# A change to a kernel

A Trainium2 kernel in Tile. Each change is traced through the code before it is run; then its result is given, and at the end why.

## The inputs

From the reference program:

~~~python
D_MODEL = 1024
BATCH = 1
SEQ = 512
DEPTH = 2
N_A = DEPTH // 2
N_B = DEPTH - N_A
POOL_WINDOWS = (2, 4, 8, 16)
N_POOL_GROUPS = len(POOL_WINDOWS)
GROUP_CH = D_MODEL // N_POOL_GROUPS
HEAD_DIM = 64
N_Q_HEADS = D_MODEL // HEAD_DIM
N_KV_HEADS = 4
Q_PER_KV = N_Q_HEADS // N_KV_HEADS
WINDOW = 128
BLOCK = 128
ROPE_THETA = 10000.0
ATTN_SCALE = 1.0 / math.sqrt(HEAD_DIM)
NEG_INF = -1e30
D_FF = 2816
CONV_WIDTH = 3
RMS_EPS = 1e-6
N_MIXERS = 2
N_A_LAYERS = (DEPTH + 1) // 2
N_B_LAYERS = DEPTH // 2
NORM_EPS = 1e-5
D_FF_2 = 4 * D_MODEL
N_MOD = 6
S5_WIDTH = D_MODEL
S5_GROUP = 16
S5_GROUPS = S5_WIDTH // S5_GROUP
S5_STATE = 64
S5_CHUNK = 128
S5_DT_MIN = 0.001
S5_DT_MAX = 0.1
M2_D_INNER = 2 * D_MODEL
M2_HEADDIM = 64
M2_HEADS = M2_D_INNER // M2_HEADDIM
M2_GROUPS = 4
M2_HPG = M2_HEADS // M2_GROUPS
M2_STATE = 128
M2_CONV = 4
M2_CHUNK = 128
M2_CONV_DIM = M2_D_INNER + 2 * M2_GROUPS * M2_STATE
M2_IN_DIM = M2_D_INNER + M2_CONV_DIM + M2_HEADS
M2_DT_MIN = 0.001
def setup_inputs(seed=0):
    out = dict(first_inputs(seed))
    for name, value in second_inputs(seed + 1).items():
        if name != "x":
            out[name + "_2"] = value
    return out
def setup_inputs(seed=0):
    import zlib
    import numpy as np
    out = dict(_drawn_inputs(seed))
    spreads = {}
    factors = {'ffn_conv_b': 3.481,
     'norm_mix_g_2': 5.718,
     'norm_mlp_g_2': 3.869,
     's5_lambda_re_2': 64.0,
     's5_lambda_im_2': 64.0,
     's5_log_dt_2': 64.0,
     's5_b_re_2': 64.0,
     's5_b_im_2': 64.0,
     's5_c_re_2': 64.0,
     's5_c_im_2': 64.0,
     's5_b_glu_2': 8.0,
     'm2_conv_b_2': 43.194,
     'm2_d_2': 52.16,
     'm2_norm_g_2': 25.917}
    for name, (base, spread) in spreads.items():
        noise = np.random.default_rng([zlib.crc32(name.encode()), seed]).standard_normal(out[name].shape)
        drawn = base * np.exp(spread * noise) if base else spread * noise
        out[name] = jnp.asarray(drawn.astype(out[name].dtype))
    for name, factor in factors.items():
        out[name] = (out[name] * factor).astype(out[name].dtype)
    return out
~~~

## The kernel

This version passes the check below. Parts that the changes do not touch are left out, as marked.

~~~python
import math
from contextlib import ExitStack
import numpy as np
import concourse.bass as bass
import concourse.tile as tile
from concourse import mybir
from concourse._compat import with_exitstack
from concourse.masks import make_identity
F32 = mybir.dt.float32
F32R = mybir.dt.float32r
I32 = mybir.dt.int32
AF = mybir.ActivationFunctionType
# ... lines 13 to 16 left out
P = 128
# ... lines 18 to 38 left out
def net_kernel(ctx: ExitStack, tc: tile.TileContext, I: dict, out: bass.AP, parts=ALL):
# ... lines 40 to 50 left out
    def nm(s):
        uid[0] += 1
        return f"{s}_{uid[0]}"
# ... lines 54 to 81 left out
    def load_vecs(tiles=None):
        for t0 in range(0, nrow, P):
            if tiles is not None and t0 // P not in tiles:
# ... lines 85 to 121 left out
    def wchunk(src, perm=False, gain=None):
# ... lines 123 to 129 left out
        if gain is not None:
# ... lines 131 to 166 left out
    class Halved:
# ... lines 168 to 172 left out
        def load(self):
            self.ch = [list(chunks(*s[:4], **s[4])) for s in self.srcs]
        def run(self, hf, xh, xl, evac=None):
            if self.ch is None:
                self.load()
            for i, s in enumerate(self.srcs):
                for q in range(s[4].get("ncol", 256) // P):
# ... lines 180 to 184 left out
                    if evac is not None and self.split_ps:
                        evac((i, q), self.ps[key], HALVES[hf])
            if evac is not None and not self.split_ps:
# ... lines 188 to 190 left out
    class Norm:
# ... lines 192 to 209 left out
        def rs(self, span, eps, out=None):
            a, b = span
            nb = (b - a) // P
            accs = list(self.acc.values())
# ... lines 214 to 230 left out
            out = tt("rs") if out is None else out
# ... lines 232 to 241 left out
    class PreNorm:
        def __init__(self, norm, eps, gain=None, modulate=None):
            self.norm, self.eps, self.gain, self.modulate = norm, eps, gain, modulate
            self.h = None
            if modulate is not None:
# ... lines 247 to 251 left out
        def run(self, span):
            if self.h is None:
# ... lines 254 to 256 left out
            for k in range(KD):
                u = tt("u")[:, ts]
                if self.gain is not None:
# ... lines 260 to 263 left out
                if self.modulate is not None:
# ... lines 265 to 442 left out
    def s5_mats(pool, dr, pr, pi, vr, vi, cr, ci, sg, buf):
# ... lines 444 to 452 left out
        for gb in range(8):
# ... lines 454 to 480 left out
            for hf in range(2):
# ... lines 482 to 486 left out
                cp = pool.tile([P, 4, 9, 16], F32, tag="cp", bufs=1, name=nm("cp"))
                tp8 = lambda a: a.unsqueeze(2).broadcast_to([P, 4, 8, 16])
                pw = lambda a: a[:, :, g4].rearrange("p t g -> p g t").unsqueeze(3).broadcast_to([P, 4, 8, 16])
                V.tensor_copy(cp[:, :, 0], cc[:, 0, o4])
                G.tensor_tensor(cp[:, :, 1:], tp8(cc[:, 0, o4]), pw(pr[:, 1:]), ALU.mult)
                G.tensor_tensor(tc_, tp8(cc[:, 1, o4]), pw(pi[:, 1:]), ALU.mult)
                G.tensor_tensor(cp[:, :, 1:], cp[:, :, 1:], tc_, ALU.add)
# ... lines 494 to 497 left out
                A.activation(c4.rearrange("p g h t -> p g t h"), cp[:, :, 1:, :], AF.Copy)
# ... lines 499 to 501 left out
                for g in range(4):
                    T.transpose(pv[:, g * P:(g + 1) * P], vp[:, g].rearrange("p s h -> p (s h)"), ident)
                    T.matmul(pk[:16, g * P:(g + 1) * P], bb[:, 0, 4 * hf + g, :],
                             cp[:, g, :8, :].rearrange("p t h -> p (t h)"), start=True, stop=True)
# ... lines 506 to 542 left out
    bg = [no_bg]
    bgps = [psmm]
    def pool_layer():
        ft, sq, dh, dl, ch = [], Norm(), [], [], []
        def start():
            with tc.tile_pool(name="plf", bufs=1, reuse_waits="tile") as fp:
# ... lines 549 to 559 left out
                for gi in range(4):
# ... lines 561 to 564 left out
                    G.affine_select(own, own, pattern=[[1, P]], compare_op=ALU.is_ge, fill=0.0, base=0,
                                    channel_multiplier=-1)
                    G.affine_select(own, own, pattern=[[-1, P]], compare_op=ALU.is_ge, fill=0.0, base=w - 1,
                                    channel_multiplier=1)
                    G.affine_select(nxt, nxt, pattern=[[-1, P]], compare_op=ALU.is_ge, fill=0.0, base=w - 1 - P,
# ... lines 570 to 572 left out
                    G.affine_select(fst, fst, pattern=[[1, P]], compare_op=ALU.is_ge, fill=0.0, base=0,
                                    channel_multiplier=-1)
                    G.affine_select(fst, fst, pattern=[[-1, P]], compare_op=ALU.is_ge, fill=0.0, base=w - 1,
# ... lines 576 to 594 left out
                        ts = slice(t * P, (t + 1) * P)
                        T.matmul(ps[:, ts], xr[t][k // 4][:, kq], B[:, 2 if t == 0 else 0, :], start=True, stop=t == 0)
                        if t:
                            T.matmul(ps[:, ts], xr[t - 1][k // 4][:, kq], B[:, 1, :], start=False, stop=True)
                    hi, lo = ht("dh"), ht("dl")
                    A.activation(hi, ps, AF.Copy, scale=vc("mix_pre_g", k))
                    V.scalar_tensor_tensor(lo, ps, vc("mix_pre_g", k), f(hi), ALU.mult, ALU.subtract)
                    dh.append(hi)
                    dl.append(lo)
                    pt = psmm()
                    for t in range(4):
                        T.transpose(pt[:, t * P:(t + 1) * P], xt[t][k // 4][:, kq], ident)
                    A.activation(xT[k], pt, AF.Copy)
            wv = I["pool_w"][0].rearrange("g (k p) n -> p (g k) n", p=P)
            for n in range(0, KD, 4):
                ch.append(wchunk(wv[:, n:n + 4, :]))
        def tail_(hf, nxt):
            a, b = HALVES[hf]
            for n in range(KD):
                q = n % 2
                wh, wl = ch[n // 4]
                qs = slice(q * P, (q + 1) * P)
                ps = psmm()
                for k in range(2):
                    kw = (n - q) % 4 + k
                    mm3(ps[:, a:b], wh[:, kw, qs], wl[:, kw, qs], dh[n - q + k][:, a:b], dl[n - q + k][:, a:b],
                        k == 0, k == 1)
                if hf == 0:
                    ft.append(at("f"))
                A.activation(ft[n][:, a:b], ps[:, a:b], AF.Copy, scale=vc("pool_scale", n))
                sq.add(ft[n], (a, b), engs(n))
        return Layer(None, None, None, start, tail_,
                     lambda span, nxt: post_add(ft, sq, "mix_post_g", 0, span, nxt))
    def ffn_layer(l, phases):
        win, wout = I["ffn_w_in"][l], I["ffn_w_out"][l]
        S_ = {"ah": [], "al": [], "ft": [], "sq": Norm()}
        hd = Halved([(win, 0, KD, 0, {}), (win, 0, KD, F1, {})], False)
        j0, j1 = phases[-1]
        tl = Halved([(wout, j0, j1 - j0, 6 * P, {})], True)
        def conv(t, ps, col):
            wv = lambda i: vc("ffn_conv_w", 3 * 44 * l + 44 * i + col)
            A.activation(t, ps, AF.Identity, bias=vc("ffn_conv_b", 44 * l + col), scale=wv(2))
            V.scalar_tensor_tensor(t[:, 1:], ps[:, :S - 1], wv(1), t[:, 1:], ALU.mult, ALU.add)
            V.scalar_tensor_tensor(t[:, 2:], ps[:, :S - 2], wv(0), t[:, 2:], ALU.mult, ALU.add)
        def glu(j, pg, pv):
            tg, tv = tt("tg"), tt("tv")
            conv(tg, pg, j)
            A.activation(tg, tg, AF.Gelu_apprx_tanh)
            conv(tv, pv, JF + j)
            V.tensor_tensor(tv, tv, tg, ALU.mult)
            hi, lo = split(tv, at)
            S_["ah"].append(hi)
            S_["al"].append(lo)
        def head(hf, pre):
            S_["pre"] = pre
            hd.run(hf, pre.hi, pre.lo)
            if hf:
                for q in range(2):
                    glu(q, hd.ps[(0, q, 0)], hd.ps[(1, q, 0)])
        def down(n, ps, span, first, last):
            ts = slice(*span)
            ft = S_["ft"]
            if first:
                ft.append(at("f"))
                A.activation(ft[n], ps, AF.Copy)
            else:
                V.tensor_tensor(ft[n][:, ts], ft[n][:, ts], ps[:, ts], ALU.add)
                if last:
                    S_["sq"].add(ft[n], span, engs(n))
        def body_():
            hh, hl = S_["pre"].hi, S_["pre"].lo
            for ph, (j0, j1) in enumerate(phases):
                for j in range(j0 if ph else 2, j1, 2):
                    pp = [psmm() for _ in range(4)]
                    cg = chunks(win, 0, KD, j * P)
                    cv = chunks(win, 0, KD, F1 + j * P)
                    for _ in range(2):
                        for i, src in enumerate((cg, cv)):
                            ch = next(src)
                            for q in range(2):
# ... lines 675 to 681 stand in the diff
                    bg[0](1)
                if last:
                    S_["h"] = S_["ah"], S_["al"]
                    project(wout, j0, j1 - j0, 0, (0, 6), S_["ah"], S_["al"], evac)
                else:
                    project(wout, j0, j1 - j0, 0, (0, 8), S_["ah"], S_["al"], evac)
                    S_["ah"], S_["al"] = [], []
        def tail_(hf, nxt):
            tl.run(hf, S_["ah"], S_["al"],
                   lambda iq, ps, span: down(6 + iq[1], ps, span, False, True))
        return Layer(lambda nxt: PreNorm(nxt, eps1, gain=("ffn_pre_g", 8 * l)), hd.load, head, body_, tail_,
                     lambda span, nxt: post_add(S_["ft"], S_["sq"], "ffn_post_g", 8 * l, span, nxt))
    def attention_layer(cp, pa):
        S_ = {"ft": [], "sq": Norm()}
        wo = I["w_o"][0]
        hd = Halved([(I["w_kv"], 0, KD, 0, {"gain": ("kv_norm_g", 0)}),
                     (I["w_kv"], 0, KD, 256, {"gain": ("kv_norm_g", 0)})], False)
        tl = Halved([(wo, 6, 2, 4 * P, {}), (wo, 6, 2, 6 * P, {})], True)
        C = {}
        def load():
            fr = cp.tile([1, P], F32, name="fr")
            for i in range(32):
                for r in range(4):
                    G.memset(fr[:, 32 * r + i:32 * r + i + 1], float(ROPE_FREQ[i]))
            sgn = cp.tile([P, 1], F32, name="sgn")
            for r in range(4):
                G.memset(sgn[32 * r:32 * r + 32], 1.0 if r % 2 else -1.0)
            pf = pa.tile([P, 4, 256], F32, tag="sc", name="pf")
            T.matmul(pf[:, 0, :P], fr, ones[0:1, :], start=True, stop=True)
            frc = cp.tile([P, 1], F32, name="frc")
            V.tensor_copy(frc, pf[:, 0, 0:1])
            posi = tt("posi", I32)
            nc.sync.dma_start(posi, I["positions"].broadcast_to([P, S]))
            cos, sin = at("cos"), at("sin")
            ang, kk = tt("ang"), tt("kk")
            V.tensor_copy(ang, posi)
            V.tensor_scalar(ang, ang, frc, None, ALU.mult)
            reduce_angle(ang, kk)
            A.activation(sin, ang, AF.Sin)
            A.activation(cos, ang, AF.Sin, scale=0.5)
            V.tensor_tensor(cos, cos, cos, ALU.mult)
            V.tensor_scalar(cos, cos, -2.0, 1.0, ALU.mult, ALU.add)
            V.tensor_scalar(sin, sin, sgn, None, ALU.mult)
            mask = cp.tile([P, 256], F32, name="mask")
            G.memset(mask, 0.0)
            G.affine_select(mask, mask, pattern=[[-1, 256]], compare_op=ALU.is_ge, fill=-1e30, base=P,
                            channel_multiplier=1)
            G.affine_select(mask, mask, pattern=[[1, 256]], compare_op=ALU.is_gt, fill=-1e30, base=0,
                            channel_multiplier=-1)
            snk = cp.tile([P, 16], F32, name="snk")
            nc.sync.dma_start(snk, I["sinks"].broadcast_to([P, 16]))
            kz = [[at("kz") for e in range(2)] for g in range(4)]
            for g in range(4):
                for e in range(2):
                    G.memset(kz[g][e][64 * (1 - e):64 * (1 - e) + 64], 0.0)
            C.update(cos=cos, sin=sin, mask=mask, snk=snk, kz=kz)
            hd.load()
        def rope(dst, ps):
            qs = tt("qs")
            for r in range(4):
                o = 32 * (r ^ 1)
                A.activation(qs[32 * r:32 * r + 32], ps[o:o + 32], AF.Copy)
            t2 = tt("t2")
            V.tensor_tensor(dst, ps, C["cos"], ALU.mult)
            V.tensor_tensor(t2, qs, C["sin"], ALU.mult)
            V.tensor_tensor(dst, dst, t2, ALU.add)
        def head(hf, pre):
            S_["pre"] = pre
            hd.run(hf, pre.hi, pre.lo)
            if not hf:
                return
            kz = C["kz"]
            for n in range(2):
                kr = tt("kr")
                rope(kr, hd.ps[(0, n, 0)])
                for h in range(2):
                    for e in range(2):
                        A.activation(kz[2 * n + h][e][64 * e:64 * e + 64], kr[64 * h:64 * h + 64], AF.Copy,
                                     scale=0.125)
            vfm = []
            for n in range(2):
                vf = tt("vf")
                A.activation(vf, hd.ps[(1, n, 0)], AF.Copy)
                vfm.append(vf)
            v2 = [at("v2").rearrange("p (h e d) -> p h e d", h=4, e=2) for t in range(4)]
            for t in range(4):
                pt = psmm()
                for n in range(2):
                    T.transpose(pt[:, n * P:(n + 1) * P], vfm[n][:, t * P:(t + 1) * P], ident)
                for e in range(2):
                    V.tensor_copy(v2[t][:, :, e, :], pt[:, :256].rearrange("p (h d) -> p h d", h=4))
            C["v2"] = v2
        def body_():
            hh, hl = S_["pre"].hi, S_["pre"].lo
            qr, oh, ol = {}, [], []
            S_["o"] = oh, ol
            def q_proj(g):
                ps = [psmm(), psmm()]
                for ch in chunks(I["w_q"][0], 0, KD, g * 256, gain=("mix_pre_g", 8)):
                    for q in range(2):
                        mm_chunk(ps[q], ch, q, hh, hl, KD, FULL)
                        yield
                qr[g] = []
                for q in range(2):
                    d = tt("qr")
                    rope(d, ps[q])
                    qr[g].append(d)
            st = {}
            def scores(b):
                g, n = divmod(b, 4)
                k0 = 0 if n else P
                nk = 256 - k0
                sc = pa.tile([P, 4, 256], F32, tag="sc", name=nm("sc"))
# ... lines 795 to 801 stand in the diff
                m, es, rd, su = (sm[:, i, :] for i in range(4))
                V.tensor_reduce(m, s[:, :, k0:], AX.X, ALU.max)
                sk = C["snk"][:, 4 * g:4 * g + 4]
                V.tensor_tensor(m, m, sk, ALU.max)
                V.tensor_tensor(es, sk, m, ALU.subtract)
                V.tensor_scalar(m, m, -1.0, None, ALU.mult)
                for r in range(4):
                    A.activation(s[:, r, k0:], s[:, r, k0:], AF.Exp, bias=m[:, r:r + 1], accum_out=su[:, r:r + 1])
                A.activation(es, es, AF.Exp)
                V.tensor_tensor(rd, su, es, ALU.add)
                V.reciprocal(rd, rd)
                G.tensor_tensor(s[:, :, k0:], s[:, :, k0:], rd.unsqueeze(2).broadcast_to([P, 4, nk]), ALU.mult)
                st[b] = s
            def turn(b):
                g, n = divmod(b, 4)
                s, pts = st[b], []
                for hf in range(0 if n else 1, 2):
                    pt = psmm().rearrange("p (r q) -> p r q", r=4)
                    for r in range(4):
                        T.transpose(pt[:, r, :], s[:, r, hf * P:(hf + 1) * P], ident)
                    pT = tt("pT").rearrange("p (r q) -> p r q", r=4)
                    if hf:
                        A.activation(pT, pt, AF.Copy)
                    else:
                        V.tensor_copy(pT, pt)
                    pts.append((hf, pT))
                st[b] = pts
            def values(b):
                g, n = divmod(b, 4)
                pts = st.pop(b)
                if n == 0:
                    for j in range(2):
                        oh.append(at("oh", F32R))
                        ol.append(at("ol", F32R))
                po = pa.tile([P, 4, P], F32, tag="po", name=nm("po"))
                for i, (hf, pT) in enumerate(pts):
                    T.matmul(po, C["v2"][n - 1 + hf][:, g].rearrange("p e d -> p (e d)"), pT,
                             start=i == 0, stop=i == len(pts) - 1)
                ns = slice(n * P, (n + 1) * P)
                pv = po.rearrange("p (j e) q -> p j e q", e=2)
                for e in range(2):
                    rows = slice(64 * e, 64 * e + 64)
                    for j in range(2):
                        hi, lo = oh[2 * g + j][rows, ns], ol[2 * g + j][rows, ns]
                        A.activation(hi, pv[rows, j, e, :], AF.Copy)
                        V.tensor_tensor(lo, pv[rows, j, e, :], f(hi), ALU.subtract)
            def o_proj(g):
                for n in range(0, KD, 2):
                    ps = [psmm(), psmm()]
                    for ch in chunks(wo, 2 * g, 2, n * P):
                        for q in range(2):
                            mm_chunk(ps[q], ch, q, oh[2 * g:], ol[2 * g:], 2, FULL)
                    for q in range(2):
                        o_evac(n + q, ps[q], FULL, g)
# ... lines 856 to 875 stand in the diff
            while fill:
                filler()
        def o_evac(n, ps, span, g):
            ts = slice(*span)
            ft = S_["ft"]
            if g == 0:
                ft.append(at("f"))
                A.activation(ft[n], ps, AF.Copy)
            else:
                V.tensor_tensor(ft[n][:, ts], ft[n][:, ts], ps[:, ts], ALU.add)
                if g == 3:
                    S_["sq"].add(ft[n], span, engs(n))
        def tail_(hf, nxt):
            oh, ol = S_["o"]
            if hf == 0:
                project(wo, 6, 2, 0, (0, 4), oh[6:], ol[6:], lambda n, ps, span: o_evac(n, ps, span, 3))
            tl.run(hf, oh[6:], ol[6:], lambda iq, ps, span: o_evac(4 + 2 * iq[0] + iq[1], ps, span, 3))
        return Layer(lambda nxt: PreNorm(nxt, eps1), load, head, body_, tail_,
                     lambda span, nxt: post_add(S_["ft"], S_["sq"], "mix_post_g", 8, span, nxt))
    def mlp_layer(i):
        w1, w2 = I["mlp_w1_2"][i], I["mlp_w2_2"][i]
        S_ = {"ah": [], "al": []}
        hd = Halved([(w1, 0, KD, 0, {}), (w1, 0, KD, 256, {})], False)
        tl = Halved([(w2, 3 * KD, KD, 6 * P, {})], True)
        def up(n, ps, span):
            r = tt("r")
            A.activation(r, ps, AF.Relu)
            G.tensor_tensor(r, r, r, ALU.mult)
            hi, lo = split(r, at)
            S_["ah"].append(hi)
            S_["al"].append(lo)
            bg[0](1)
        def head(hf, pre):
            S_["pre"] = pre
            hd.run(hf, pre.hi, pre.lo, None)
            if hf:
                for p_ in range(2):
                    for q in range(2):
                        up(2 * p_ + q, hd.ps[(p_, q, 0)], FULL)
        def down(n, ps, span, nxt=None):
            ts = slice(*span)
            V.scalar_tensor_tensor(xT[n][:, ts], ps[:, ts], md(i, 5, n), xT[n][:, ts], ALU.mult, ALU.add)
            if nxt is not None:
                nxt.add(xT[n], span, engs(n))
            bg[0](1)
        def body_():
            for q in range(4):
                if q:
                    S_["ah"], S_["al"] = [], []
                project(w1, 0, KD, q * 1024, (0 if q else 4, 8), S_["pre"].hi, S_["pre"].lo, up)
                if q < 3:
                    project(w2, q * KD, KD, 0, (0, 8), S_["ah"], S_["al"], down)
        def tail_(hf, nxt):
            if hf == 0:
                project(w2, 3 * KD, KD, 0, (0, 6), S_["ah"], S_["al"], lambda n, ps, span: down(n, ps, span, nxt))
            tl.run(hf, S_["ah"], S_["al"], lambda iq, ps, span: down(6 + iq[1], ps, span, nxt))
        return Layer(lambda nxt: PreNorm(nxt, eps2, modulate=(i, 3, "norm_mlp_g_2")), hd.load, head, body_, tail_,
                     lambda span, nxt: None)
    def s5_layer(dr, pool, pa):
        S_ = {"gh": [None] * KD, "gl": [None] * KD}
        win, wg = I["s5_w_in_2"][0], I["s5_w_glu_2"][0]
        hd = Halved([(win, 0, KD, 0, {"perm": True})], False)
        tl = Halved([(wg, 0, KD, 6 * P, {}), (wg, 0, KD, D + 6 * P, {})], True)
        g3 = lambda a: a.rearrange("p (g c) -> p g c", g=8)
        U, vt, ct, rot, xs = {}, {}, {}, {}, {}
        def tabs(n):
            if n < KD:
                vt[n] = [at("vt") for _ in range(2)]
                for i in range(2):
                    nc.gpsimd.dma_start(vt[n][i], dr["tab"][n][:, 1024 + 512 * i:1536 + 512 * i])
                rot[n] = [at("rot") for _ in range(2)]
                for i in range(2):
                    nc.gpsimd.dma_start(rot[n][i], dr["tab"][n][:, 512 * i:512 * i + 512])
        def ctabs(n):
            if n < KD:
                ct[n] = pool.tile([P, 2, 8, P], F32, tag="ct", bufs=2, name=nm("ct"))
                nc.gpsimd.dma_start(ct[n].rearrange("p i g j -> p (i g j)"), dr["tab"][n][:, 2048:])
        def u_out(n, ps):
            usc = tt("usc")
            A.activation(usc.rearrange("p (s c) -> p s c", s=8), ps.rearrange("p (c s) -> p s c", s=8), AF.Copy)
# ... lines 956 to 964 left out
        def states(n):
            cs, sn = rot.pop(n)
# ... lines 967 to 976 left out
            vt.pop(n)
# ... lines 978 to 990 left out
        def outputs(n):
            py = pa.tile([P, 512], F32, tag="py", bufs=1, name=nm("py"))
# ... lines 993 to 997 left out
            ct.pop(n), U.pop(n), xs.pop(n)
# ... lines 999 to 1032 left out
        def glu(n, pv, pg, span, nxt=None):
# ... lines 1034 to 1038 left out
            if S_["nxt"] is not None:
                S_["nxt"].add(xT[n], span, engs(n))
        def body_():
            hh, hl = S_["pre"].hi, S_["pre"].lo
            ps = {}
            for j in range(2, KD + 4):
                if j < KD:
                    if j % 2 == 0:
                        chs = list(chunks(win, 0, KD, j * P, perm=True))
# ... lines 1048 to 1050 left out
                    u_out(j, ps.pop(j))
                if j == KD:
                    pp = [psmm() for _ in range(4)]
                    c0 = [list(chunks(wg, 0, KD, c)) for c in (0, D)]
# ... lines 1055 to 1066 left out
        def tail_(hf, nxt):
            S_["nxt"] = nxt
            gh, gl = S_["gh"], S_["gl"]
            if hf == 0:
# ... lines 1071 to 1073 left out
                for n in (2, 4):
                    pp = [psmm() for _ in range(4)]
                    cv, cg = chunks(wg, 0, KD, n * P), chunks(wg, 0, KD, D + n * P)
                    for _ in range(2):
                        for i, src in enumerate((cv, cg)):
                            ch = next(src)
# ... lines 1080 to 1083 left out
            if tl.ch is None:
# ... lines 1085 to 1093 left out
    def ssd_layer(pool, dpool, pa):
# ... lines 1095 to 1105 left out
        def load():
            tri = pool.tile([P, P], F32, name="tri")
            G.memset(tri, 0.25)
            G.affine_select(tri, tri, pattern=[[1, P]], compare_op=ALU.is_ge, fill=0.0, base=0,
# ... lines 1110 to 1124 left out
        def steps_dt(pd):
# ... lines 1126 to 1132 left out
            it = iter(sc)
            exp_exact(e, lambda d: next(it)[:, :P].bitcast(d))
# ... lines 1135 to 1239 left out
        def o_evac(n, ps, span):
            ts = slice(*span)
            V.scalar_tensor_tensor(xT[n][:, ts], ps[:, ts], md(1, 2, n), xT[n][:, ts], ALU.mult, ALU.add)
            if S_["nxt"] is not None:
# ... lines 1244 to 1272 left out
        def st2(i):
# ... lines 1274 to 1291 left out
            if c < 3:
# ... lines 1293 to 1295 left out
                if state is None:
# ... lines 1297 to 1317 left out
        def st3(i):
# ... lines 1319 to 1321 left out
            yy = y.pop(c)
# ... lines 1323 to 1348 left out
        def run(gen, n=None):
            while n is None or n > 0:
                if next(gen, gen) is gen:
                    return
                n = None if n is None else n - 1
# ... lines 1354 to 1392 left out
    class Background:
        def __init__(self):
            self.gens = []
        def __call__(self, n):
            for g in list(self.gens):
                for _ in range(n):
                    if next(g, self) is self:
                        self.gens.remove(g)
                        break
        def drain(self):
            while self.gens:
                self(1)
    def finish(last, span, fin, gf):
        dst = out.rearrange("b (t p) d -> (b t) p d", p=P)
        for t in range(span[0] // P, span[1] // P):
            y = fin.tile([P, D], F32, tag="y", bufs=2, name=nm("y"))
            sq = tt("fq")
            ss = fin.tile([P, 4], F32, tag="fs", bufs=2, name=nm("fs"))
            for hf in range(2):
                pt = psmm()
                for k in range(4):
                    T.transpose(pt[:, k * P:(k + 1) * P], xT[4 * hf + k][:, t * P:(t + 1) * P], ident)
                V.tensor_copy(y[:, hf * 512:(hf + 1) * 512], pt)
                A.activation(sq, pt, AF.Square, accum_out=ss[:, hf:hf + 1])
            if last:
                V.tensor_tensor(ss[:, 2:3], ss[:, 0:1], ss[:, 1:2], ALU.add)
                A.activation(ss[:, 2:3], ss[:, 2:3], AF.Sqrt, bias=eps2, scale=1.0 / D)
                V.reciprocal(ss[:, 3:4], ss[:, 2:3])
                V.scalar_tensor_tensor(y, y, ss[:, 3:4], gf, ALU.mult, ALU.mult)
            nc.sync.dma_start(dst[t], y)
    dr = {"r8": cst.tile([P, 64], F32, name="r8")}
    dpl = ctx.enter_context(tc.tile_pool(name="dpl", bufs=1, space=DRAM))
    dr["tab"] = dpl.tile([8, P, 4096], F32, name="d_tab")
    dr["u"] = dpl.tile([8, 8, 8192], F32, name="d_u")
    dr["y"] = dpl.tile([8, 8, 8192], F32, name="d_y")
    dr["kflat"] = dpl.tile([64, 16, 256], F32, name="d_k")
    dr["k"] = dr["kflat"].rearrange("g h (z j) -> g h z j", z=2)
    class Source:
        def tail(self, hf, nxt):
            pass
        def chain(self, span, nxt):
            for k in range(KD):
                nxt.add(xT[k], span, engs(k))
    work = Background()
    bg[0] = work
    names = [p for p in parts if p != "final"]
    prev = Source()
    if names[0] != "pool":
        load_vecs()
        load_x()
    open_pools = []
    def opened(key, **kw):
        stack = ExitStack()
        p_ = stack.enter_context(tc.tile_pool(name=key, bufs=1, reuse_waits="tile", **kw))
        open_pools.append((key, stack))
        return p_
    def close(*keys):
        while open_pools and open_pools[-1][0] in keys:
            open_pools.pop()[1].close()
    def start_ada(i):
        work.gens.append(ada_units(opened("adp"), i))
    def start_tables():
        keep = opened("stk")
        psb = opened("psb", space=PSUM)
        bgps[0] = lambda: psb.tile([P, 512], F32, tag="b", bufs=3, name=nm("pb"))
        work.gens.append(s5_tables(keep, dr))
    def end_tables():
        work.drain()
        close("stk", "psb")
        bgps[0] = psmm
    s5_on = "s5" in names
    ada_on = [any(p in names for p in q) for q in (("s5", "mlp0"), ("ssd", "mlp1"))]
    ada_due = [i for i in range(2) if ada_on[i]]
    tables_due, toeplitz_due = s5_on, s5_on
    for name in names:
        if name == "pool":
            prev = pool_layer()
            prev.body()
            continue
        if name == "ffn0":
            layer = ffn_layer(0, ((0, 8), (8, 16), (16, 22)))
            seam(prev, layer)
            if tables_due:
                start_tables()
            layer.body()
            if tables_due:
# ... lines 1479 to 1486 stand in the diff
            close("atc", "atps")
        elif name == "ffn1":
            layer = ffn_layer(1, ((0, 12), (12, 22)))
            seam(prev, layer)
            if tables_due:
# ... lines 1492 to 1497 stand in the diff
            layer.body()
            work.drain()
            close("stz", "adp")
        else:
            if tables_due:
                start_tables()
                end_tables()
                tables_due = False
            if toeplitz_due:
                work.gens.append(s5_toeplitz(opened("stz"), dr))
                toeplitz_due = False
            if ada_due and (name[-1] == "1" or name == "ssd" or ada_due[0] == 0):
                start_ada(ada_due.pop(0))
                work.drain()
                close("stz", "adp")
            if name == "s5":
                layer = s5_layer(dr, opened("s5p"), opened("s5ps", space=PSUM))
            elif name == "ssd":
                layer = ssd_layer(opened("sdp"), dpl, opened("sdps", space=PSUM))
            else:
                layer = mlp_layer(int(name[-1]))
            seam(prev, layer)
            if name == "mlp0" and ada_due:
                start_ada(ada_due.pop(0))
            layer.body()
            work.drain()
            close("adp", "s5p", "s5ps", "sdp", "sdps")
        prev = layer
    last = "final" in parts
    fin = opened("fin")
    gf = None
    if last:
        gf = fin.tile([P, D], F32, name="gf")
        nc.sync.dma_start(gf, I["final_norm_g_2"].unsqueeze(0).broadcast_to([P, D]))
    nxt = None if names[-1] in ("mlp0", "mlp1", "s5", "ssd") else Norm()
    for hf in range(2):
        prev.tail(hf, nxt)
        prev.chain(HALVES[hf], nxt)
        finish(last, HALVES[hf], fin, gf)
    close("fin")
_INS = [
    "x", "positions", "mix_pre_g", "mix_post_g", "pool_w", "pool_scale", "kv_norm_g", "w_kv", "w_q", "w_o",
    "sinks", "ffn_pre_g", "ffn_post_g", "ffn_w_in", "ffn_conv_w", "ffn_conv_b", "ffn_w_out", "c_2", "ada_w_2",
    "ada_b_2", "norm_mix_g_2", "norm_mlp_g_2", "mlp_w1_2", "mlp_w2_2", "s5_w_in_2", "s5_lambda_re_2",
    "s5_lambda_im_2", "s5_log_dt_2", "s5_b_re_2", "s5_b_im_2", "s5_c_re_2", "s5_c_im_2", "s5_d_2",
    "s5_w_glu_2", "s5_b_glu_2", "m2_w_in_2", "m2_conv_w_2", "m2_conv_b_2", "m2_dt_bias_2", "m2_a_log_2",
    "m2_d_2", "m2_norm_g_2", "m2_w_out_2", "final_norm_g_2",
]
def kernel(**inputs):
    import concourse.bacc as bacc
    from concourse.bass_utils import run_bass_kernel_spmd
    nc = bacc.Bacc("TRN2", target_bir_lowering=False, num_devices=1)
    arrays, aps = {}, {}
    for name in _INS:
        a = np.ascontiguousarray(inputs[name])
        arrays[f"in_{name}"] = a
        aps[name] = nc.dram_tensor(f"in_{name}", a.shape, mybir.dt.from_np(a.dtype), kind="ExternalInput").ap()
    out = nc.dram_tensor("out_0", (1, S, D), F32, kind="ExternalOutput").ap()
    with tile.TileContext(nc, schedule_with_timeline_sim=True) as tc:
        net_kernel(tc, aps, out)
    r = run_bass_kernel_spmd(nc, [arrays], core_ids=[0])
    return r.results[0]["out_0"]
~~~

## The check

Each version is built for the chip and then run in the instruction-level simulator with its race detector on. The run must end, and the outputs must be finite and agree with the reference within bounds. A version can fail by a data race, a semaphore race, a deadlock, NaN or inf, wrong values, a read of memory that it has not written, or a refusal by the build. The simulator fills memory that was never written with NaN and refuses most reads of bytes that still belong to an earlier tile. Tile gives a tile its slot at its first write; tiles of one tag take their slots in the order in which the code first writes them, while other ready work may be reordered; a deadlock over slots is found when the kernel is built. The race detector takes semaphore waits and drains, with what follows from them, as order. Queue order serves between TensorE's matmuls and transposes, except in the row-tile case below; on another engine it does not order a compute instruction's write after an earlier compute instruction's read, whatever the distance. It also counts as data races, when nothing orders them, two engines on one PSUM bank and 32-partition quadrant, reads included; two matmuls from different row tiles of one tiling mode into one bank and quadrant; and two Pool instructions in which different Q7 cores both read or both write the same 16 partitions, the cores being counted from each operand's start partition. A wait on an engine's compute instruction covers its earlier compute instructions. Most reads of SBUF or PSUM bytes last written under another tensor's name are refused, padding included.

## Change 1, to the kernel above

~~~diff
--- before.py
+++ after.py
@@ -675,7 +675,7 @@
                                 mm_chunk(pp[2 * i + q], ch, q, hh, hl, KD, FULL)
                     for q in range(2):
                         glu(j + q, pp[q], pp[2 + q])
-                    bg[0](2)
+                    bg[0](3)
                 last = ph == len(phases) - 1
                 def evac(n, ps, span):
                     down(n, ps, span, ph == 0, last)
@@ -795,7 +795,7 @@
                 for r in range(4):
                     T.matmul(sc[:, r, k0:], qr[g][r // 2][:, n * P:(n + 1) * P],
                              C["kz"][g][r % 2][:, n * P - P + k0:n * P + P], start=True, stop=True)
-                s = cp.tile([P, 4, 256], F32, tag="s", bufs=2, name=nm("s"))
+                s = cp.tile([P, 4, 256], F32, tag="s", bufs=4, name=nm("s"))
                 V.tensor_tensor(s[:, :, k0:], sc[:, :, k0:],
                                 C["mask"][:, k0:].unsqueeze(1).broadcast_to([P, 4, nk]), ALU.add)
                 sm = cp.tile([P, 4, 4], F32, tag="st", bufs=4, name=nm("st"))
@@ -856,20 +856,23 @@
                     yield
             for _ in q_proj(0):
                 pass
-            fill = [q_proj(1), q_proj(2), o_proj(0), q_proj(3), o_proj(1), o_proj(2)]
+            fill = [(q_proj(1), 0), (q_proj(2), 0), (o_proj(0), 4), (q_proj(3), 0), (o_proj(1), 8), (o_proj(2), 12)]
+            done = [0]
             def filler():
-                while fill:
-                    if next(fill[0], fill) is not fill:
-                        return
-                    fill.pop(0)
-            for b in range(16 + 2):
+                for it in list(fill):
+                    if it[1] <= done[0]:
+                        if next(it[0], fill) is not fill:
+                            return
+                        fill.remove(it)
+            for b in range(16 + 3):
                 if b < 16:
                     scores(b)
-                if 0 <= b - 1 < 16:
-                    turn(b - 1)
+                if 0 <= b - 2 < 16:
+                    turn(b - 2)
                 filler()
-                if 0 <= b - 2 < 16:
-                    values(b - 2)
+                if 0 <= b - 3 < 16:
+                    values(b - 3)
+                    done[0] += 1
                 if b % 2:
                     filler()
                 bg[0](1)
@@ -1479,8 +1482,6 @@
                 end_tables()
                 tables_due = False
         elif name == "attn":
-            if ada_due[:1] == [0]:
-                start_ada(ada_due.pop(0))
             layer = attention_layer(opened("atc"), opened("atps", space=PSUM))
             seam(prev, layer)
             layer.body()
@@ -1492,6 +1493,8 @@
                 start_tables()
                 end_tables()
                 tables_due = False
+            if ada_due[:1] == [0]:
+                start_ada(ada_due.pop(0))
             if toeplitz_due:
                 work.gens.append(s5_toeplitz(opened("stz"), dr))
                 toeplitz_due = False
~~~

### Trace

1. The hunks in order.
 - ffn `body_`: `bg[0](2)` becomes `bg[0](3)`. It touches background steps in both ffn layers.
 - `scores`: tag `s` in pool `atc` goes from `bufs=2` to 4. One tile is 4*256*4 = 4096 B, so this adds 8192 B per partition.
 - attention `body_`: `fill` entries become (generator, gate), and `filler` skips gated entries. `turn` lags by 2, `values` by 3, and the loop has 19 trips. It touches `qr`, `st`, tags `s`, `sc`, `po`, the `pT` tiles, and the `psmm` PSUM tiles.
 - attn branch: `start_ada` is removed.
 - ffn1 branch: `start_ada` is added before the toeplitz generator is opened.

2. Is `qr[g]` set before `scores(4*g)` reads it? `q_proj` takes two chunks with two yields each, since the ffn code also draws exactly two chunks for KD. That is 4 yields, and the fifth `next` runs `rope` and fills `qr[g]`. Filler calls fall as: b=0: 1; b=1: 2,3; b=2: 4; b=3: 5,6; b=4: 7; b=5: 8,9; b=6: 10; b=7: 11,12; b=8: 13; b=9: 14,15; b=10: 16; b=11: 17,18. Call 5 ends q1 and starts q2, before `scores(4)`. Call 9 ends q2, before `scores(8)`.

3. The third group is the tight one. `done` becomes 1 at the end of b=3, hence 3 after b=5 and 4 after b=6. At call 9 `done` is 2 (b=5's `values` follows its first filler).

4. Correction to step 3: call 8 precedes `values(2)`, and call 9 is the `if b % 2` call after it, so `done` is 3 at call 9. Either way `o_proj(0)` with gate 4 is skipped and q3 takes its first yield. Call 10 gives q3's second. Calls 11 to 14 run `o_proj(0)`. Call 15 ends it and gives q3's third yield. Call 16 gives the fourth, and call 17 at b=11 sets `qr[3]`. `scores(12)` comes in the next trip, so the key exists.

5. Does any `o_proj` read `oh`/`ol` columns not yet written? `o_proj(0)` starts at call 11 with `done[0]` = 4, so blocks 0..3 are traced. `o_proj(1)` starts in call 17 at b=11, where `done` is 8. Calls 18, 19, 20 continue and 21 (b=13) ends it. `o_proj(2)` needs 12, reached at the end of b=14, so it runs from call 23 to 27 (b=15 to 17). `o_proj(0)` stands first among them in the list and is removed before `o_proj(1)` can run, so `ft.append` for g == 0 precedes the adds.

6. Can the last `while fill: filler()` spin? At b=18 `values(15)` makes `done` 16, so no gate stays shut. Iterating `list(fill)` while calling `fill.remove(it)` works on a copy. Tuples compare by generator identity, so the right one leaves.

7. Loop ends: b=0 runs only `scores(0)`. b=2 first runs `turn(0)`. b=3 runs `turn(1)` then `values(0)`, whose `pts` came from b=2. b=18 runs `values(15)` after `turn(15)` at b=17. `st.pop(b)` always finds a list rather than the raw tile.

8. Tag `s`: at trip b, tiles b, b-1 and b-2 are live, three of four slots. Tile b+4 takes a slot after `turn(b)`'s transposes, traced earlier. `sm` is used only inside `scores`, and `pT` still spans one trip, as `turn` and `values` keep distance one.

9. The new interleaving: q3 holds two `psmm` tiles up to call 17, with accumulations opened at calls 9 and 10 and closed at calls 15 and 16, while `o_proj(0)` writes four pairs and `turn` writes its tiles. Is this a slot cycle? The definition of `psmm` is left out. The ffn holds four at once by `pp = [psmm() for _ in range(4)]`, so at least four slots exist. Slots are drawn from a free pool. With q3 holding two, at least two remain, which is one `o_proj` pair, or one `pt` at a time. Every such tile is freed by `o_evac` or a copy that needs nothing from q3. A cycle would require a fixed rotation of slots plus weight slots behind the o-projection, and the printed code does not show that.

10. Do q3's open banks lose accumulation state? The Trainium skill's PSUM page says `first_mm` clears bits over the output's own 2 KiB bank only. Live `psmm` tiles are separate [P, 512] float32 banks, so `o_proj(0)`'s `start` does not reach q3's sums. q3's first chunk is consumed by calls 9 and 10, and its second is drawn at call 15, unless `chunks` prefetches (left out).

11. Long-lived `at` tiles: before q3's last matmul (call 16), eight `f` tiles and the `oh`/`ol` of groups 0 and 1 exist. Under the old order call 16 was also q3's fourth yield, with the same set. No added demand arises there.

12. SBUF: +8 KiB in `atc`, while `adp` no longer lies beneath it during attention. The size of `adp` is left out, so no total can be formed. In ffn1 the open pair is `adp` then `stz`, as it was, and `close("stz", "adp")` pops both from the top.

13. Is modulation 0 ready in time? In ffn1 the body has 5 + 5 trips of `bg[0](3)`, then `work.drain()` empties both generators before the pools close. Its reader, `md(0, ...)` in the s5 layer, comes at the next `seam`. During attention `work.gens` is empty, so `bg[0](1)` does nothing. After ffn1's `start_ada`, `ada_due` holds [1], started in mlp0.

14. `bg[0](3)` in ffn0: the tables generator ends sooner or in `end_tables`' drain. Its PSUM tiles come from `psb` with three slots, written in code order, so only placement shifts. In ffn1 both generators run after `glu` has consumed the four. Whether ada holds a PSUM tile over a yield lies in left-out lines.

15. Weighing: no operand, engine or shape changes, and every `qr`, `oh` and `st` read has its writer traced first. The riskiest new access is q3's PSUM pair kept open across `o_proj(0)`, closed by the separate banks and by `o_evac` freeing each pair. Left over are slot deadlock or lack of space in unseen lines. The forecast is a pass.

Verdict before the run: it passes the check (chance of passing: 83 in 100).

### Result

The version passed the check.

## Why change 1 passed

A near version read memory that it had not written, or went out of bounds:

~~~text
RuntimeError: Attempt to read data for sbuf tensor oh_902_5661 (id: 755) accessed memory that's potentially conflicting with
  - lo_635_4043 (line 55, id: 526)
~~~

From that version to this one:

~~~diff
--- before.py
+++ after.py
@@ -857,10 +857,12 @@
             for _ in q_proj(0):
                 pass
-            fill = [q_proj(1), q_proj(2), o_proj(0), q_proj(3), o_proj(1), o_proj(2)]
+            fill = [(q_proj(1), 0), (q_proj(2), 0), (o_proj(0), 4), (q_proj(3), 0), (o_proj(1), 8), (o_proj(2), 12)]
+            done = [0]
             def filler():
-                while fill:
-                    if next(fill[0], fill) is not fill:
-                        return
-                    fill.pop(0)
+                for it in list(fill):
+                    if it[1] <= done[0]:
+                        if next(it[0], fill) is not fill:
+                            return
+                        fill.remove(it)
             for b in range(16 + 3):
                 if b < 16:
@@ -871,4 +873,5 @@
                 if 0 <= b - 3 < 16:
                     values(b - 3)
+                    done[0] += 1
                 if b % 2:
                     filler()
~~~

`o_proj(g)` multiplies full-width `oh`/`ol` tiles, while `values(b)` fills them one 128-column block at a time. The easiest break is therefore an `o_proj` step traced before its group's fourth `values`.

With `values` three trips behind, the ungated list of the near version reaches `o_proj(0)` at filler call 9, the second call of b=5. Only `values(0)` to `values(2)` have been traced then, and `values(3)` comes at b=6. The matmuls would read columns 384 to 511 of `oh`, which nothing has written. That fits the refused read of `oh_902_5661` over bytes of `lo_635_4043`; that this is the group 0 read is likely, since it is traced first, but the message names no instruction, and the ungated `o_proj(2)`, reached at call 21 (b=13) before `values(11)`, has the same fault.

Here `if it[1] <= done[0]` holds `(o_proj(0), 4)` back. At calls 9 and 10 `done[0]` is 3, so `q_proj(3)` runs, and `o_proj(0)` starts at call 11, after `values(3)`. `o_proj(1)` starts at call 17 with 8 done, `o_proj(2)` at call 23 with 12. `q_proj(3)` still ends at call 17 in b=11, before `scores(12)`.

The code and the message decide this: dependencies follow trace order, so a read traced before its write gets no wait on it.

The trace in hindsight. The forecast was right. Step 5 decided it, with the call counts of steps 2 and 4; its gate values recount correctly. Step 3 is false in "At call 9 `done` is 2": call 9 follows `values(2)`, so it is 3, as step 4 corrects. The conclusion is unchanged, because 3 is still below 4.

Step 9 (`psmm` slots), step 10 (whether `chunks` prefetches), step 12 (`adp` size) and step 14 (what the background generators hold) rested on left-out lines. The pass settles that space and slots suffice in this build, and that no race, deadlock or value error arises in the check. It settles nothing about a chip run (not run).

To carry over. When a consumer of whole tiles is interleaved by call count with a producer that fills them block by block, and the producer's lag is changed, recount at which call the consumer is first traced and whether the last block's write is traced before it.
